# A change to a kernel

A Trainium2 kernel in raw Bass. Each change is traced through the code before it is run; then its result is given, and at the end why.

## The inputs

From the reference program:

~~~python
D_MODEL = 1024
BATCH = 1
SEQ = 512
DEPTH = 2
GRID_W = 64
CTX_LEN = 256
N_MIXERS = 4
HEAD_DIM = 64
ATTN_SCALE = HEAD_DIM ** -0.5
ROPE_THETA = 10000.0
NORM_EPS = 1e-6
Q_BLOCK = 128
N_MOD = 6
DA_HEADS = D_MODEL // (2 * HEAD_DIM)
NA_HEADS = D_MODEL // HEAD_DIM
NA_ROWS_MAX = 8
NA_COLS = 16
LRU_WIDTH = D_MODEL
LRU_BLOCK = 256
LRU_BLOCKS = LRU_WIDTH // LRU_BLOCK
LRU_CONV = 4
LRU_C = 8.0
GQA_Q_HEADS = D_MODEL // HEAD_DIM
GQA_KV_HEADS = GQA_Q_HEADS // 4
D_FF = 4 * D_MODEL
N_META = 16
BLOCK = 128
WINDOW = 128
RET_HEADS = 8
RET_QK_DIM = D_MODEL // 16
RET_V_DIM = D_MODEL // 8
ATT_Q_HEADS = 8
ATT_KV_HEADS = 2
ATT_GROUP = ATT_Q_HEADS // ATT_KV_HEADS
ATT_HEAD_DIM = D_MODEL // 16
ROPE_DIM = ATT_HEAD_DIM // 4
ROPE_THETA_2 = 500000.0
XPOS_THETA = 10000.0
D_FF_2 = 4 * D_MODEL
EPS = 1e-6
NEG_INF = -1e30
RET_QK = RET_HEADS * RET_QK_DIM
RET_V = RET_HEADS * RET_V_DIM
ATT_Q = ATT_Q_HEADS * ATT_HEAD_DIM
ATT_KV = ATT_KV_HEADS * ATT_HEAD_DIM
def setup_inputs(seed=0):
    out = dict(first_inputs(seed))
    for name, value in second_inputs(seed + 1).items():
        if name != "x":
            out[name + "_2"] = value
    return out
def setup_inputs(seed=0):
    import zlib
    import numpy as np
    out = dict(_drawn_inputs(seed))
    spreads = {}
    factors = {'norm1_g': 7.991,
     'a_q_norm_g': 8.0,
     'a_k_norm_g': 8.0,
     'a_lambda_q1': 4.96,
     'a_lambda_k1': 7.683,
     'a_lambda_q2': 4.882,
     'a_lambda_k2': 6.884,
     'a_subln_g': 3.7,
     'b_q_norm_g': 8.0,
     'b_k_norm_g': 8.0,
     'b_rpb': 23.563,
     'norm_mix_post_2': 7.536,
     'norm_ff_pre_2': 2.99,
     'norm_ff_post_2': 9.009,
     'attn_sink_2': 8.0}
    for name, (base, spread) in spreads.items():
        noise = np.random.default_rng([zlib.crc32(name.encode()), seed]).standard_normal(out[name].shape)
        drawn = base * np.exp(spread * noise) if base else spread * noise
        out[name] = jnp.asarray(drawn.astype(out[name].dtype))
    for name, factor in factors.items():
        out[name] = (out[name] * factor).astype(out[name].dtype)
    return out
~~~

## The kernel

This version passes the check below. Parts that the changes do not touch are left out, as marked.

~~~python
import itertools
from contextlib import ExitStack
import numpy as np
import concourse.bass as bass
from concourse import mybir
F32 = mybir.dt.float32
F32R = mybir.dt.float32r
ALU = mybir.AluOpType
ACT = mybir.ActivationFunctionType
AX = mybir.AxisListType.X
P = 128
D = 1024
# ... lines 13 to 33 left out
class Tokens:
# ... lines 35 to 40 left out
    def rows(self, span):
# ... lines 42 to 45 left out
    def then_inc(self, sem, value):
        return self
    def wait_ge(self, sem, value):
        return self
    def matmul(self, *a, **k):
        return self
# ... lines 52 to 58 left out
    def tick(self, sem, *events, by=1):
        if sem not in self.sems:
            self.sems[sem] = self.new("s_" + sem)
        self.count[sem] = self.count.get(sem, 0) + by
        here = (self.sems[sem], self.count[sem])
        self.newest[sem.split("_")[0]] = here
        for event in events:
            self.place[event] = here
        return self.sems[sem], by
    def at(self, *event):
        return self.place.get(event, (None, 0))
# ... lines 70 to 75 left out
    def wait_ge(self, sem, value):
        if value > self.passed.get(id(sem), 0):
            self.passed[id(sem)] = value
            self.engine.wait_ge(sem, value)
# ... lines 80 to 103 left out
class Fill:
    def __init__(self, calls, total, *pieces):
        self.pieces, self.due, self.share = [iter(p) for p in pieces], 0.0, total / calls
    def __call__(self, us=None):
        self.due += self.share if us is None else us
        while self.due > 0 and self.pieces:
            cost = next(self.pieces[0], None)
            if cost is None:
                self.pieces.pop(0)
            else:
                self.due -= cost
    def rest(self):
        self(1e9)
# ... lines 117 to 119 left out
def sweep(n, stages, fill, tail=()):
# ... lines 121 to 138 left out
        values(i)
        fill()
    return lambda: scale_out(n - 1), lambda: turn_out(n - 1)
def beside(main, side, every):
    due = 0.0
    for cost in main:
        yield cost
# ... lines 146 to 153 stand in the diff
    done = 0
    for i in range(turns):
        if done * turns < (i + 1) * pieces:
            next(side, None)
            done += 1
        yield
    yield from side
# ... lines 161 to 171 left out
def program(nc, t):
    stack = ExitStack()
    with stack:
# ... lines 175 to 202 left out
        SHARED = con("shape_constants", t["con_shared"].shape[1])
# ... lines 204 to 206 left out
        ones, pair_ones, quarters = SHARED[:, 352:353], SHARED[:, 353:355], SHARED[:, 355:357]
# ... lines 208 to 210 left out
        ROWS = con("mod_rows", 2 * P)[:, :]
        MOD = [con(f"mod{i}", 96) for i in range(2)]
# ... lines 213 to 287 left out
        tick, at, note = signals.tick, signals.at, signals.note
# ... lines 289 to 351 left out
        def mod(layer, v, k, s):
            j = 2 * (KT * v + k) + s
            return MOD[layer][:, j:j + 1]
        def source(key):
            name, i = key
            return t[name][i]
        def heads_cost(layer):
            return 2 * product_cost(q_tokens(layer)) + 2 * product_cost(ALL) + sum(cost_N(6)) + 10.0
# ... lines 360 to 372 stand in the diff
                    fill.rest()
            scale_out, turn_out = tail
            scale_out()
            fill(product_cost(q_tokens(layer), 6))
            turn_out()
            fill.rest()
        order, number, split_slot, done_with, bank_of = [], {}, {}, {}, {}
        def view_of(*job):
            return BANK[bank_of[job]]
        def tensor_program(e):
            holder, idle = [None] * 8, list(range(8))
            order.clear()
            def weight(key, split=True):
                n = len(order)
                order.append((key, split))
                number[key] = n
# ... lines 389 to 391 left out
            def take(*job):
                b = idle.pop(0)
                if holder[b] is not None:
                    e.wait_ge(*at("free", *holder[b]))
                holder[b] = job
                bank_of[job] = b
                return BANK[b]
            def close(*job):
                idle.append(bank_of[job])
# ... lines 401 to 406 left out
            def product_span(job, n, xhi, xlo, tok, span, ready, kt=KT, cols=None, k0=0):
                lo, hi = tok.spans[span]
                h, l = weight_parts(n, kt, cols)
                view = take(*job, span)
# ... lines 411 to 423 left out
                close(*job, span)
# ... lines 425 to 428 left out
            def first_products(jobs, xhi, xlo, norm, span, beside):
# ... lines 430 to 433 left out
                banks = [take(*job, span) for job, n, tok in jobs[0:2]]
# ... lines 435 to 437 left out
                for k in range(KT):
# ... lines 439 to 448 left out
                    beside(k)
                for job, n, tok in jobs[0:2]:
                    close(*job, span)
# ... lines 452 to 458 left out
            def product_N(job, weights, xhi, xlo, tiles, ready, last):
                pair, h, l = weights
                view = take(*job)
# ... lines 462 to 477 left out
                close(*job)
            def statistics(norm, span):
                e.wait_ge(*at("sum", norm, KT - 2, span))
                e.wait_ge(*at("sq", norm, KT - 1, span))
                view = take("stat", norm, span)
                for i, lo, n in norm_tokens(norm).rows(span):
# ... lines 484 to 487 left out
                close("stat", norm, span)
            def broadcast(norm, span):
                a = norm_tokens(norm).spans[span][0]
                view = take("bc", norm, span)
                e.wait_ge(*at("ri", norm, span))
                for i, lo, n in norm_tokens(norm).rows(span):
# ... lines 494 to 498 left out
            def last_product(job, key, xhi, xlo, tok, ready, new=True, **how):
                return lambda span: product_span(job, weight(key) if new and span == 0 else number[key], xhi, xlo,
                                                 tok, span, ready, **how)
            def turn(post, norm, last, fences, jobs, xhi, xlo):
# ... lines 503 to 518 left out
                if post and not free:
                    statistics(norm, 0)
                    broadcast(norm, 0)
                    close("bc", post, 0)
                    close("bc", post, 1)
                rows = post if free else norm
                def beside(k):
                    if k == 3:
                        statistics(rows, 1)
                    if k == 6:
                        broadcast(rows, 1)
                jobs = [(job, weight(key), tok) for job, key, tok in jobs]
                first_products(jobs, xhi, xlo, norm, 0, beside)
                close("bc", rows, 0)
                first_products(jobs, xhi, xlo, norm, 1, nothing)
# ... lines 534 to 548 stand in the diff
                            view = take("mod", layer, m0)
                        e.wait_ge(*at("raw", n))
                        for k in range(KT):
                            m = e.matmul(view[32 * (k % 4):32 * (k % 4) + 32, P * i:P * i + P], csp[:, k, :],
# ... lines 553 to 567 stand in the diff
                    view = take("mod0", k)
                    e.wait_ge(*at("first", k))
                    e.wait_ge(*at("cs"))
                    for i in range(2):
                        for c in range(KT):
                            m = e.matmul(view[32 * (c % 4):32 * (c % 4) + 32, P * i:P * i + P], csp[:, c, :],
                                         FIRST[2 * k + i][:, c, :], start=(c < 4), stop=(c >= 4))
                    m.then_inc(*tick("pe_mod", ("modp0", k)))
                    return view
                def columns_of(k, view):
                    e.wait_ge(*at("shared"))
                    e.wait_ge(*at("rows0", k))
                    for i in range(2):
                        m = e.matmul(view[:, 256 + 2 * i:258 + 2 * i], FIRST_ROWS[k % 2][:, P * i:P * i + P], quarters,
                                     start=True, stop=True)
                    m.then_inc(*tick("pe_mod", ("modq0", k)))
                    close("mod0", k)
                view = rows(0)
                for k in range(KT):
                    behind = view
                    if k + 1 < KT:
                        view = rows(k + 1)
# ... lines 590 to 595 left out
                close("bc", norm, 0)
                close("bc", norm, 1)
            def project_heads(layer, g, w, ready):
# ... lines 599 to 601 left out
                def finish(hh, kind):
# ... lines 603 to 605 left out
                    if (hh, kind) == (0, 0):
                        stat.append(take("hs", layer, g))
# ... lines 608 to 611 left out
                    if layer == 0:
                        job = ("rot", layer, g, hh, kind)
                        view = take(*job)
# ... lines 615 to 617 left out
                        close(*job)
# ... lines 619 to 629 left out
                for part in range(3):
                    yield from product_N(("v", layer, g, part), weights, H_HI, H_LO, (2 * P * part, 2 * P * part + P),
                                         ready, part == 2)
                    if part == 0:
                        finish(*before)
                        close("hs", layer, g)
                        yield 1.5
                for hh in range(2):
                    e.wait_ge(*at("hi48", layer, g))
                    for span, (a, _) in enumerate(ALL.spans):
                        job = ("ks", layer, g, hh, span)
                        view = take(*job)
# ... lines 642 to 648 left out
                        close(*job)
                    yield 2.0
                note("pe", "projected", layer, g, "pe")
            def diff_units(g, fill, tail):
                b = g % 2
                def score(i):
# ... lines 655 to 660 left out
                    upper = take("s", 0, g, i, 0)
                    if qt < 4:
                        both = take("s", 0, g, i, 2)
                        scores(upper, 0, 0, N_LAT).then_inc(*tick("pe_scoreu", ("s", 0, g, i, 0)))
                        scores(both[:, 256:512], 1, N_LAT, N_ALL).then_inc(*tick("pe_scorel", ("half", 0, g, i)))
                        lower = take("s", 0, g, i, 1)
# ... lines 667 to 669 left out
                    else:
                        lower = take("s", 0, g, i, 1)
                        scores(upper, 0, N_LAT, N_ALL).then_inc(*tick("pe_scoreu", ("s", 0, g, i, 0)))
                        scores(lower, 1, N_LAT, N_ALL).then_inc(*tick("pe_scorel", ("s", 0, g, i, 1)))
                def expo(i):
                    for part in range(3 if DIFF[i][1] < 4 else 2):
                        close("s", 0, g, i, part)
                def turn_weights(i):
                    e.wait_ge(*at("w", 0, g, i))
                    for part, kts in enumerate((range(first_key(DIFF[i][1]) // P, 4), range(4, 6))):
                        if kts:
                            job = ("t", 0, g, i, part)
                            view = take(*job)
# ... lines 683 to 686 left out
                            close(*job)
                def values(i):
                    hh, qt = DIFF[i]
                    kts = range(first_key(qt) // P, 6)
                    view = take("o", 0, g, i)
# ... lines 692 to 697 left out
                def turn_out(i):
                    close("o", 0, g, i)
                    view = take("ot", 0, g, i)
                    e.wait_ge(*at("out", 0, g, i))
                    e.transpose(view[:, 0:P], ON[i % 2], ident).then_inc(*tick("pe_value", ("ot", 0, g, i)))
                    close("ot", 0, g, i)
# ... lines 704 to 706 left out
            def near_units(g, fill, tail):
                b = g % 2
                def score(i):
                    tt, qt = NEAR[i]
                    e.wait_ge(*at("kd", 1, g, 1))
                    views = [take("s", 1, g, i, s) for s in range(2)]
# ... lines 713 to 720 left out
                    for s in range(2):
                        close("s", 1, g, i, s)
                def turn_weights(i):
                    for s in range(2):
                        view = take("t", 1, g, i, s)
# ... lines 726 to 729 left out
                        close("t", 1, g, i, s)
                def values(i):
                    tt, qt = NEAR[i]
                    view = take("o", 1, g, i)
# ... lines 734 to 742 left out
                    close("o", 1, g, i)
# ... lines 744 to 746 left out
            def attention_layer(layer, side):
# ... lines 748 to 758 left out
                attention_groups(layer, count, units, lambda h: project_heads(layer, h, w, ready), side, split_heads, output_part)
# ... lines 760 to 768 left out
            def mlp(name, xhi, xlo, hid, tok, ends, w1, w2, ready, side=()):
                side = iter(side)
                def hidden(q):
                    return lambda k: (("mh", name, q, k), ("ml", name, q, k))
                for q in range(4):
                    if q:
                        note("pe", "quarter", name, q, "pe")
                    for m in range(KT):
                        if q or m >= TURN:
                            run(product_T(("w1", name, q, m), (w1, KT * q + m), xhi, xlo, tok, ready))
                            next(side, None)
# ... lines 780 to 782 left out
                    for m in range(KT if q < 3 else KT - TURN):
                        run(product_T(("w2", name, q, m), (w2, KT * q + m), hid[0], hid[1], tok, hidden(q)))
                        next(side, None)
                run(side)
# ... lines 787 to 792 left out
            def rotate(job, x, perm, copied, tok):
                e.wait_ge(*copied)
                e.wait_ge(*at("tables"))
                for span, (lo, hi) in enumerate(tok.spans):
                    view = take(*job, span)
                    e.matmul(view[:, 0:hi - lo], perm, x[:, lo:hi], start=True, stop=True).then_inc(
                        *tick("pe_row", (*job, span)))
                    close(*job, span)
            def hybrid_layer(layer):
# ... lines 802 to 819 left out
                def ret_scores(g, span):
# ... lines 821 to 824 left out
                    for j, (k0, nk) in enumerate(ROW_TILES):
                        views = [take("rs", layer, g, span, j, s) for s in range(2)]
# ... lines 827 to 831 left out
                        for s in range(2):
                            close("rs", layer, g, span, j, s)
                def ret_values(g, span):
                    lo, hi = tok.spans[span]
                    e.wait_ge(*at("rvd", layer, g, 2))
                    for s in range(2):
                        job = ("ro", layer, g, span, s)
                        view = take(*job)
# ... lines 840 to 844 left out
                        close(*job)
                def ret_statistics(g, span):
                    a = tok.spans[span][0]
                    view = take("rst", layer, g, span)
                    for s in range(2):
                        e.wait_ge(*at("rsq", layer, g, span, s))
                        for t_, (_, lo, n) in enumerate(tok.rows(span)):
# ... lines 852 to 854 left out
                    close("rst", layer, g, span)
                def ret_broadcast(g, span):
                    a = tok.spans[span][0]
                    e.wait_ge(*at("rvp", layer, g, span))
                    for s in range(2):
                        job = ("rb", layer, g, span, s)
                        view = take(*job)
                        for t_, (_, lo, n) in enumerate(tok.rows(span)):
# ... lines 863 to 866 left out
                        close(*job)
# ... lines 868 to 887 left out
                for g in range(4):
                    fill = Fill(6, 2 * product_cost(HYBRID) + sum(cost_N(5)) + 1.0, ret_project(g + 1)) if g < 3 else \
                        Fill(6, 4 * product_cost(tok), *(gate_retention(m_) for m_ in range(4)))
# ... lines 891 to 904 left out
                for part, tiles in enumerate((ROW_TILES[0:4], ROW_TILES[4:5])):
                    job = ("wvt", layer, part)
                    view = take(*job)
# ... lines 908 to 910 left out
                    close(*job)
                fill = Fill(3 * len(units) + 1, 7 * product_cost(tok) + 3.0, win_project(1, 2, 3),
                            *(gate_retention(m_) for m_ in range(4, KT)))
                def score(i):
# ... lines 915 to 919 left out
                    views = [take("s", 2, layer, i, s) for s in range(2)]
# ... lines 921 to 929 left out
                    for s in range(2):
                        close("s", 2, layer, i, s)
                def turn_weights(i):
                    _, nq, ts, _ = geometry(units[i][1])
                    for s in range(2):
                        view, x = take("t", 2, layer, i, s), WS[i % 2][s][0:nq]
# ... lines 936 to 940 left out
                        close("t", 2, layer, i, s)
                def values(i):
                    _, nq, ts, _ = geometry(units[i][1])
                    view = take("o", 2, layer, i)
# ... lines 945 to 954 left out
                    close("o", 2, layer, i)
# ... lines 956 to 994 left out
        def scalar_program(e):
            split_to = [0]
            def split_ahead(job_weight):
                i, ahead, n = job_weight, LOOK, job_weight
                while ahead and i + 1 < len(order) and i + 1 < n + N_RAW:
                    i += 1
                    ahead -= order[i][1]
                split_up_to(i)
            def split_up_to(i):
                while split_to[0] <= i and split_to[0] < len(order):
                    n = split_to[0]
                    split_to[0] += 1
                    if order[n][1]:
# ... lines 1008 to 1012 left out
                        e.activation(whi[s % N_SPLIT][:, 0:kt, :], raw[n % N_RAW][:, 0:kt, :], ACT.Copy).then_inc(
                            *tick("act_split", ("hi", n)))
            by_slot = {s: n for n, s in split_slot.items()}
            def product_T(key, tok, evacuate=None, kt=KT):
                split_ahead(number[key])
# ... lines 1018 to 1021 left out
            def product_N(key, tiles):
                split_ahead(number[key])
# ... lines 1024 to 1044 left out
            def high(norm, k, span, hhi):
                lo, hi = norm_tokens(norm).spans[span]
                if norm[0] == "ff":
                    e.wait_ge(*at("px", norm_before[norm], k, span))
                    e.activation(hhi[:, k, lo:hi], x_hyb(k)[:, lo:hi], ACT.Copy,
# ... lines 1050 to 1053 left out
                if norm[0] in ("n1", "n2"):
                    m = e.activation(hhi[:, k, lo:hi], SCR[:, k % 2, lo:hi], ACT.Identity,
                                     bias=mod(norm[1], 0 if norm[0] == "n1" else 3, k, stream(lo)))
                else:
                    m = e.activation(hhi[:, k, lo:hi], SCR[:, k % 2, lo:hi], ACT.Copy)
                m.then_inc(*tick("act_norm", ("hh", norm, k, span)))
            def turn(post, norm, count, last, splits, hhi):
# ... lines 1061 to 1063 left out
                for i in range(count):
                    if i in splits:
                        split_up_to(number[splits[i]])
# ... lines 1067 to 1081 left out
            def first_norm():
# ... lines 1083 to 1094 left out
                def high(k):
                    e.wait_ge(*at("nt", norm, k))
                    for s, (a, b) in enumerate(ALL.spans):
                        m = e.activation(H_HI[:, k, a:b], SCR[:, k % 2 * 4, a:b], ACT.Identity, bias=mod(0, 0, k, s))
                    m.then_inc(*tick("act_norm", ("hh", norm, k, 0), ("hh", norm, k, 1)))
                for k in range(KT):
                    e.wait_ge(*at("modp0", k))
                    if k > 1:
                        e.wait_ge(*at("modq0", k - 2))
                    e.activation(FIRST_ROWS[k % 2], view_of("mod0", k)[:, 0:2 * P], ACT.Copy).then_inc(
                        *tick("act_mod", ("rows0", k)))
                    if k == 3:
                        split_ahead(0)
                    if k:
# ... lines 1109 to 1127 stand in the diff
                b = g % 2
                before = False
                for hh in range(2):
                    for kind in range(2):
                        def evacuate(span, lo, hi):
                            job = ("qk", layer, g, hh, kind, span)
                            view = view_of(*job)
                            e.wait_ge(*at("prod", *job))
                            for other in OTHERS:
                                e.wait_ge(*at("units", layer, g - 2, other))
                            e.activation(QK[b][:, 2 * kind + hh, lo:hi], view[:, 0:hi - lo], ACT.Copy,
# ... lines 1139 to 1148 left out
                for part in range(3):
# ... lines 1150 to 1155 left out
                    if layer == 1 and part < 2:
                        r = (slice(HD, P), slice(0, HD))[part]
                        e.activation(V_EDGE[b][r], tiles[r], ACT.Copy)
                    e.activation(V[b][:, 2 * part:2 * part + 2, :], tiles, ACT.Copy).then_inc(
# ... lines 1160 to 1164 left out
            def diff_units(g, fill, tail):
# ... lines 1166 to 1190 left out
                def turn_weights(i):
                    e.wait_ge(*(at("o", 0, g, i - 1) if i else at("o", 0, g - 1, 11)))
                    for part, (a, c) in enumerate(ALL.spans):
                        if a >= first_key(DIFF[i][1]):
                            job = ("t", 0, g, i, part)
                            e.wait_ge(*at(*job))
                            e.activation(WT[:, a:c], view_of(*job)[:, 0:c - a], ACT.Copy).then_inc(
# ... lines 1198 to 1203 left out
                def turn_out(i):
# ... lines 1205 to 1208 left out
                    e.activation(OT[:, k, P * qt:P * qt + P], view_of("ot", 0, g, i)[:, 0:P], ACT.Copy,
# ... lines 1210 to 1214 left out
            def near_units(g, fill, tail):
# ... lines 1216 to 1221 left out
                def turn_weights(i):
                    e.wait_ge(*(at("o", 1, g, i - 1) if i else at("o", 1, g - 1, 7)))
                    for s in range(2):
                        job = ("t", 1, g, i, s)
                        e.wait_ge(*at(*job))
                        e.activation(NWT[s], view_of(*job), ACT.Copy).then_inc(
                            *tick("act_attn", ("wt", 1, g, i, s), ("free", *job)))
                def turn_out(i):
# ... lines 1230 to 1232 left out
                    e.activation(OT[:, k, 0:N_LAT].rearrange("p (r c) -> p c r", c=GRID_W)[:, 16 * qt:16 * qt + 16, :],
                                 view_of("o", 1, g, i)[:, 0:P].rearrange("p (c r) -> p c r", r=8), ACT.Copy).then_inc(
# ... lines 1235 to 1238 left out
            def attention_layer(layer, side):
# ... lines 1240 to 1242 left out
                def head_split(k):
                    e.wait_ge(*at("projected", layer, 3, "pe"))
                    e.wait_ge(*at("head", layer, k))
                    e.activation(H_HI[:, k, 0:tok.n], OT[:, k, 0:tok.n], ACT.Copy).then_inc(
# ... lines 1247 to 1255 left out
                attention_groups(layer, count, units, lambda h: project_heads(layer, h, w), side, split_heads, output_part)
# ... lines 1257 to 1259 left out
                split_ahead(number[wo2, 0])
# ... lines 1261 to 1265 left out
            def mlp(name, hid, tok, ends, w1, w2, finish, side=()):
                side = iter(side)
                a, n = tok.spans[0][0], tok.n
                for q in range(4):
                    for m in range(KT):
                        j = m % 2
                        first = q == 0 and m < TURN
                        split_ahead(number[w1, KT * q + m])
# ... lines 1274 to 1282 left out
                        e.activation(hid[0][:, m, a:n], SCR[:, 2 + j, a:n], ACT.Copy).then_inc(
                            *tick("act_mlp", ("mh", name, q, m)))
                        if not first:
                            next(side, None)
                    for m in range(KT if q < 3 else KT - TURN):
                        split_ahead(number[w2, KT * q + m])
                        for span in range(len(tok.spans)):
                            finish(q, m, span)
                        next(side, None)
                run(side)
                split_ahead(number[w2, KT * 4 - TURN])
# ... lines 1294 to 1304 left out
            def hybrid_layer(layer):
# ... lines 1306 to 1308 left out
                def ret_project(g):
                    b = g % 2
                    for kind, dst, sc in ((0, RQ, SCALE), (1, RK, 1.0)):
                        def evacuate(span, lo, hi):
# ... lines 1313 to 1316 left out
                            e.activation(dst[:, b, lo:hi], view_of(*job)[:, 0:hi - lo], ACT.Copy, scale=sc).then_inc(
# ... lines 1318 to 1344 left out
                def ret_out(g, span):
                    lo, hi = tok.spans[span]
                    for s in range(2):
                        job = ("ro", layer, g, span, s)
                        e.wait_ge(*at(*job))
                        e.activation(OR[:, 2 * g + s, lo:hi], view_of(*job)[:, 0:hi - lo], ACT.Copy).then_inc(
# ... lines 1351 to 1363 left out
                split_up_to(number[w_in, 9])
# ... lines 1365 to 1367 left out
                for g in range(4):
                    fill = Fill(6, 2 * product_cost(HYBRID) + sum(cost_N(5)) + 1.0, ret_project(g + 1)) if g < 3 else \
                        Fill(6, 4 * product_cost(tok), *(gate_retention(m_) for m_ in range(4)))
# ... lines 1371 to 1374 left out
                def win_project(*tiles):
                    for i in tiles:
                        x, of = (AQ[:, i, :], tok) if i < 4 else (AK, HYBRID)
                        def evacuate(span, lo, hi):
                            job = ("win", layer, i, span)
                            e.wait_ge(*at("prod", *job))
                            e.activation(x[:, lo:hi], view_of(*job)[:, 0:hi - lo], ACT.Copy).then_inc(
# ... lines 1382 to 1386 left out
                def evacuate_v(span, lo, hi):
                    job = ("wv", layer, span)
                    e.wait_ge(*at("prod", *job))
                    e.activation(OA[:, 3, lo:hi], view_of(*job)[:, 0:hi - lo], ACT.Copy).then_inc(
# ... lines 1391 to 1393 left out
                e.activation(AV[:, 0:4, :], view_of("wvt", layer, 0).rearrange("p (j c) -> p j c", c=P),
                             ACT.Copy).then_inc(*tick("act_proj", ("free", "wvt", layer, 0)))
                e.wait_ge(*at("wvt", layer, 1))
                e.activation(AV[0:N_META, 4, :], view_of("wvt", layer, 1)[0:N_META, 0:P], ACT.Copy).then_inc(
                    *tick("act_proj", ("wvd", layer), ("free", "wvt", layer, 1)))
                fill = Fill(3 * len(units) + 1, 7 * product_cost(tok) + 3.0, win_project(1, 2, 3),
# ... lines 1400 to 1411 left out
                def turn_weights(i):
# ... lines 1413 to 1415 left out
                    for s in range(2):
                        view, to = view_of("t", 2, layer, i, s), WWT[s]
                        e.wait_ge(*at("t", 2, layer, i, s))
                        e.activation(to[:, 0:P * len(ts)].rearrange("p (j c) -> p j c", c=P)[:, :, 0:nq],
                                     view[:, 0:P * len(ts)].rearrange("p (j c) -> p j c", c=P)[:, :, 0:nq], ACT.Copy)
                        e.activation(to[0:N_META, 384:384 + nq], view[0:N_META, 384:384 + nq], ACT.Copy).then_inc(
                            *tick("act_attn", ("wt", 2, layer, i, s), ("free", "t", 2, layer, i, s)))
                def turn_out(i):
# ... lines 1424 to 1426 left out
                    e.activation(OA[:, pr, q0:q0 + nq], view_of("o", 2, layer, i)[:, 0:nq], ACT.Copy).then_inc(
# ... lines 1428 to 1432 left out
                for m_ in range(KT):
                    e.activation(OR_HI[:, m_, first:], OR[:, m_, first:], ACT.Copy).then_inc(*tick("act_split", ("rh", layer, m_)))
                for m_ in range(4):
                    e.activation(OA_HI[:, m_, first:], OA[:, m_, first:], ACT.Copy).then_inc(*tick("act_split", ("ah", layer, m_)))
# ... lines 1437 to 1451 left out
                for k in range(KT):
                    e.activation(U_HI[:, k, first:], OR[:, k, first:], ACT.Copy).then_inc(*tick("act_split", ("xh", layer, k)))
                w_mo, w1 = f"w_mix_o{layer}", f"w_ff1_{layer}"
                def mixed(m_, span):
# ... lines 1456 to 1458 left out
                    e.activation(MO[:, m_, lo:hi], view_of(*job)[:, 0:hi - lo], ACT.Copy).then_inc(
                        *tick("act_mix", ("mo", layer, m_, span), ("free", *job)))
                    square(("mix", layer), m_, span, MO[:, m_, :], "mo", layer, m_)
                for m_ in range(KT - TURN):
                    split_ahead(number[w_mo, m_])
                    for span in range(2):
                        mixed(m_, span)
                split_ahead(number[w_mo, KT - TURN])
# ... lines 1467 to 1469 left out
                def finish(q, m, span):
                    lo, hi = tok.spans[span]
                    if q == 0:
                        job = ("w2", ("ffn", layer), q, m, span)
                        e.wait_ge(*at("prod", *job))
                        e.activation(OR[:, m, lo:hi], view_of(*job)[:, 0:hi - lo], ACT.Copy).then_inc(
# ... lines 1476 to 1511 left out
        def vector_program(e):
            split_to = [0]
            def split_ahead(n):
                i, ahead, last = n, LOOK, n + N_RAW
                while ahead and i + 1 < len(order) and i + 1 < last:
                    i += 1
                    ahead -= order[i][1]
                split_up_to(i)
# ... lines 1520 to 1530 left out
            def product_T(key, tok, evacuate=None, kt=KT):
                split_ahead(number[key])
# ... lines 1533 to 1536 left out
            def product_N(key, tiles):
                split_ahead(number[key])
# ... lines 1539 to 1543 left out
            def mean_square(norm, span):
                rows, view = norm_tokens(norm).rows(span), view_of("stat", norm, span)
# ... lines 1546 to 1551 left out
                for part in ([rows[0:1], rows[1:]] if rows[0][2] < P else [rows]):
# ... lines 1553 to 1559 left out
            def guard(layer):
                norm, m = ("ff", layer), None
                tiles = [row for span in range(2) for row in norm_tokens(norm).rows(span)]
                for span in range(2):
# ... lines 1564 to 1566 left out
                    for i, _, n in norm_tokens(norm).rows(span):
# ... lines 1568 to 1574 left out
            def normalise(norm, span):
# ... lines 1576 to 1584 left out
                def low(k):
# ... lines 1586 to 1589 left out
                    if block:
                        m = e.scalar_tensor_tensor(
                            out=hlo[:, k, lo:hi], in0=tmp, scalar=mod(layer, 0 if name == "n1" else 3, k, s), in1=high,
# ... lines 1593 to 1633 left out
            def turn(post, norm, count, last, splits):
# ... lines 1635 to 1640 left out
                for i in range(count):
# ... lines 1642 to 1647 left out
                    if i in splits and i + 1 < count:
                        split_up_to(number[splits[i]])
# ... lines 1650 to 1664 left out
                        next(tiles)
                mean_square(post if free else norm, 1)
                if count - 1 in splits:
                    split_up_to(number[splits[count - 1]])
                run(tiles)
                run(post_norm(post, 1, norm) if free else normalise(norm, 1))
            def modulation(layer, m_from, m_to, by_pairs):
# ... lines 1672 to 1693 stand in the diff
                    e.wait_ge(*at("sq", norm, k))
                    e.wait_ge(*at("sum", norm, k - 1))
                    e.tensor_tensor(SCR[:, 5, :], SCR[:, 5, :], SCR[:, 3 + k % 2, :], ALU.add).then_inc(
                        *tick("dve_norm", ("sum", norm, k), ("sum", norm, k, 0), ("sum", norm, k, 1)))
                for span in range(2):
                    mean_square(norm, span)
                e.wait_ge(*at("lam3"))
# ... lines 1701 to 1711 left out
                def low(k):
                    e.wait_ge(*at("hh", norm, k, 1))
                    for s, (a, b) in enumerate(ALL.spans):
                        m = e.scalar_tensor_tensor(
                            out=H_LO[:, k, a:b], in0=SCR[:, k % 2 * 4, a:b], scalar=mod(0, 0, k, s),
                            in1=H_HI[:, k, a:b].bitcast(F32), op0=ALU.add, op1=ALU.subtract)
                    m.then_inc(*tick("dve_norm", ("hl", norm, k, 0), ("hl", norm, k, 1)))
                for k in range(KT):
                    e.wait_ge(*at("modq0", k))
                    e.tensor_tensor(ms[:, :, k, :], view_of("mod0", k)[:, 256:260].rearrange("p (v s) -> p v s", v=2),
                                    bias[:, :, k:k + 1].to_broadcast([P, 2, 2]), ALU.add).then_inc(
                        *tick("dve_mod", ("modd", 0, k), ("free", "mod0", k)))
                    e.wait_ge(*at("modd", 0, k))
                    e.tensor_scalar(GS[:, 2 * k:2 * k + 2], ms[:, 1, k, :], 1.0, vec("norm1", k), ALU.add,
                                    ALU.mult).then_inc(*tick("dve_mod", ("gs0", k)))
# ... lines 1727 to 1739 left out
                split_ahead(0)
            def gain_scale(norm):
# ... lines 1742 to 1745 left out
                e.wait_ge(*at("modd", layer, KT * (v + 1) - 1))
# ... lines 1747 to 1754 left out
            def add_residual(layer, v, k, job, span, a, b, events, *earlier):
                e.wait_ge(*at("modd", layer, KT * v + KT - 1))
                e.wait_ge(*at(*earlier))
                e.wait_ge(*at("prod", *job, span))
                e.scalar_tensor_tensor(out=x_all(k, b)[:, a:b], in0=view_of(*job, span)[:, 0:b - a],
                                       scalar=mod(layer, v, k, stream(a)), in1=x_all(k, b)[:, a:b], op0=ALU.mult,
# ... lines 1761 to 1902 left out
            def attention_layer(layer, side):
# ... lines 1904 to 1922 left out
                attention_groups(layer, count, units, lambda h: project_heads(layer, h, w), side, split_heads, output_part)
# ... lines 1924 to 1926 left out
                split_ahead(number[wo2, 0])
# ... lines 1928 to 1933 left out
            def mlp(name, hid, tok, w1, w2, finish, side=()):
                side = iter(side)
                a, n = tok.spans[0][0], tok.n
                for q in range(4):
                    for m in range(KT):
                        split_ahead(number[w1, KT * q + m])
# ... lines 1940 to 1949 left out
                        if q or m >= TURN:
                            next(side, None)
                        if (name[0], q, m) == ("ffn", 1, 0):
                            guard(name[1])
                    for m in range(KT if q < 3 else KT - TURN):
                        split_ahead(number[w2, KT * q + m])
                        for span in range(len(tok.spans)):
                            finish(q, m, span, tok)
                        next(side, None)
                run(side)
                split_ahead(number[w2, KT * 4 - TURN])
# ... lines 1961 to 1982 left out
            def hybrid_layer(layer):
# ... lines 1984 to 1986 left out
                def centre_values(g, part, rows, nj):
# ... lines 1988 to 1996 left out
                    e.scalar_tensor_tensor(
                        out=RV[g % 2][0:rows, 2 * part:2 * part + nj, :].rearrange("p j (s c) -> p (j s) c", s=2),
                        in0=sums.unsqueeze(2).to_broadcast([rows, 2 * nj, P]), scalar=-1.0 / P, in1=v, op0=ALU.mult,
                        op1=ALU.add).then_inc(*tick("dve_proj", ("rvd", layer, g, part), ("free", *job)))
                def ret_project(g):
# ... lines 2002 to 2004 left out
                    for part, rows, nj in ((0, P, 2), (1, P, 2), (2, N_META, 1)):
                        yield from product_N((w_in, 8 + 2 * g), nj)
                        centre_values(g, part, rows, nj)
# ... lines 2008 to 2050 left out
                def ret_variance(g, span):
                    rows = tok.rows(span)
# ... lines 2053 to 2056 left out
                    for n, c in [(N_META, slice(0, 1)), (P, slice(1, 3))] if len(rows) == 3 else [(P, slice(0, 2))]:
# ... lines 2058 to 2089 left out
                split_up_to(number[w_in, 9])
# ... lines 2091 to 2093 left out
                for g in range(4):
                    fill = Fill(6, 2 * product_cost(HYBRID) + sum(cost_N(5)) + 1.0, ret_project(g + 1)) if g < 3 else \
                        Fill(6, 4 * product_cost(tok), *(gate_retention(m_) for m_ in range(4)))
# ... lines 2097 to 2111 left out
                fill = Fill(3 * len(units) + 1, 7 * product_cost(tok) + 3.0, win_project(1, 2, 3),
# ... lines 2113 to 2178 left out
                for m_ in range(KT - TURN + 1):
                    split_ahead(number[f"w_mix_o{layer}", m_])
# ... lines 2181 to 2220 left out
        def pool_program(e):
# ... lines 2222 to 2234 left out
            def inverse_rms(norm, span):
                rows = norm_tokens(norm).rows(span)
                c = slice(rows[0][0], rows[-1][0] + 1)
# ... lines 2238 to 2248 left out
            def turn(post, norm, count):
# ... lines 2250 to 2271 left out
                    return
                odd = norm[0] not in ("n1", "n2")
                for k in (1, 3) if odd else ():
                    odd_low(norm, k, 0)
                inverse_rms(norm, 1)
                for span, ks in ((0, (5, 7)), (1, (1, 3, 5, 7))) if odd else ():
                    for k in ks:
# ... lines 2279 to 2286 stand in the diff
                turned = [("xr", layer, g - 1, 1, 1)]
                def finish(hh, kind):
                    if layer == 0:
                        e.wait_ge(*at("axial"))
                        e.wait_ge(*at("xq", layer, g, hh, kind))
                        e.wait_ge(*at(*turned[0]))
                        e.tensor_tensor(SCR2[:, 512:1024], QK[b][:, 2 * kind + hh, 0:N_LAT], AXC, ALU.mult).then_inc(
# ... lines 2294 to 2311 left out
                for c, cost in zip((0, 12, 24, 36), cost_N(4)):
# ... lines 2313 to 2315 left out
                    yield cost
# ... lines 2317 to 2366 left out
            def attention_layer(layer, side):
# ... lines 2368 to 2376 left out
                attention_groups(layer, count, units, lambda h: project_heads(layer, h), side, split_heads, output_part)
# ... lines 2378 to 2380 left out
            def hybrid_layer(layer):
# ... lines 2382 to 2414 left out
                for g in range(4):
                    fill = Fill(6, 2 * product_cost(HYBRID) + sum(cost_N(5)) + 1.0, ret_project(g + 1)) if g < 3 else \
                        Fill(6, 4 * product_cost(tok), *(gate_retention(m_) for m_ in range(4)))
# ... lines 2418 to 2436 left out
                fill = Fill(3 * len(units) + 1, 7 * product_cost(tok) + 3.0, win_project(1, 2, 3),
# ... lines 2438 to 2556 left out
def shape_constants():
# ... lines 2558 to 2578 left out
    quarters = (i[:, None] % 32 == np.arange(2)[None, :]).astype(f)
# ... lines 2580 to 2604 left out
def layout(a):
# ... lines 2606 to 2609 left out
    rows = lambda x: np.ascontiguousarray(x.reshape(-1, KT, P).transpose(2, 1, 0))
# ... lines 2611 to 2625 left out
        out[f"w_mod{i}"] = tiles_of(a["w_mod"][i])
# ... lines 2627 to 2650 left out
~~~

## The check

Each version is built for the chip and then run in the instruction-level simulator with its race detector on. The run must end, and the outputs must be finite and agree with the reference within bounds. A version can fail by a data race, a semaphore race, a deadlock, NaN or inf, wrong values, a read of memory that it has not written, or a refusal by the build. The simulator fills memory that was never written with NaN and refuses most reads of bytes that still belong to an earlier tile.

## Change 1, to the kernel above

~~~diff
--- before.py
+++ after.py
@@ -146,8 +146,6 @@
         due += cost
         if due >= every:
             due -= every
-            yield from itertools.islice(side, 1)
-            yield from itertools.islice(main, 1)
             yield from itertools.islice(side, 1)
     yield from side
 def paced(side, pieces, turns):
@@ -360,13 +358,13 @@
         def attention_groups(layer, n, units, heads, side, splits, output):
             tail, side = (), iter(side)
             for g in range(4):
-                cost = (layer == 0) * (8 * 0.7 + 4 * 0.2)
+                cost = (layer == 0) * 4 * 1.6
                 if g < 3:
                     fill = Fill(3 * n + 1, heads_cost(layer) + cost,
-                                beside(heads(g + 1), itertools.islice(side, 8), heads_cost(layer) / 4.5))
+                                beside(heads(g + 1), itertools.islice(side, 4), heads_cost(layer) / 4.5))
                 else:
                     out = KT * product_cost(q_tokens(layer), 6)
-                    fill = Fill(3 * n + 1, out + cost, splits(), itertools.islice(side, 2),
+                    fill = Fill(3 * n + 1, out + cost, splits(), itertools.islice(side, 1),
                                 beside(output(), side, out / 3.5))
                 tail = units(g, fill, tail)
                 if g < 3:
@@ -534,15 +532,19 @@
                 close("bc", rows, 1)
             def modulation(layer, m_from, m_to, by_pairs):
                 def turn_rows(m0):
-                    view = view_of("mod", layer, m0)
+                    view = take("modc", layer, m0)
                     e.wait_ge(*at("rows", layer, m0))
                     for i in range(2):
-                        m = e.matmul(view[:, 256 + 2 * i:258 + 2 * i], ROWS[:, P * i:P * i + P], quarters,
+                        m = e.matmul(view[:, 2 * i:2 * i + 2], ROWS[:, P * i:P * i + P], quarters,
                                      start=True, stop=True)
                     m.then_inc(*tick("pe_mod", ("modq", layer, m0)))
-                    close("mod", layer, m0)
+                    close("modc", layer, m0)
                 for m0 in range(m_from, m_to, 2):
+                    if m0 > m_from and by_pairs:
+                        turn_rows(m0 - 2)
                     for i in range(2):
+                        if m0 > m_from and i and not by_pairs:
+                            turn_rows(m0 - 2)
                         n = weight((f"w_mod{layer}", m0 + i), split=False)
                         w = raw[n % N_RAW]
                         if i == 0:
@@ -553,15 +555,11 @@
                                          w[:, k, :], start=(k < 4), stop=(k >= 4))
                         m.then_inc(*tick("pe_mod", ("modp", layer, m0 + i)))
                         done_with[n] = ("modp", layer, m0 + i)
-                        if i == 0 and m0 > m_from and not by_pairs:
-                            turn_rows(m0 - 2)
+                        if i:
+                            close("mod", layer, m0)
                         if i or not by_pairs:
-                            yield 1.4 if by_pairs else 0.8
-                    if by_pairs:
-                        turn_rows(m0)
-                        yield 0.2
-                if not by_pairs:
-                    turn_rows(m_to - 2)
+                            yield 1.6 if by_pairs else 0.8
+                turn_rows(m_to - 2)
             def first_norm():
                 norm = ("n1", 0)
                 def rows(k):
@@ -1109,19 +1107,15 @@
                         high(k - 1)
                 high(KT - 1)
             def modulation(layer, m_from, m_to, by_pairs):
-                def copy(m0):
-                    e.wait_ge(*at("modp", layer, m0 + 1))
-                    e.wait_ge(*(at("modq", layer, m0 - 2) if m0 else at("modq", layer - 1, 46)))
-                    e.activation(ROWS, view_of("mod", layer, m0)[:, 0:2 * P], ACT.Copy).then_inc(
-                        *tick("act_mod", ("rows", layer, m0)))
                 for m0 in range(m_from, m_to, 2):
                     for i in range(2):
                         split_ahead(number[f"w_mod{layer}", m0 + i])
                         if i or not by_pairs:
-                            yield 1.4 if by_pairs else 0.8
-                    copy(m0)
-                    if by_pairs:
-                        yield 0.2
+                            yield 1.6 if by_pairs else 0.8
+                    e.wait_ge(*at("modp", layer, m0 + 1))
+                    e.wait_ge(*(at("modq", layer, m0 - 2) if m0 else at("modq", layer - 1, 46)))
+                    e.activation(ROWS, view_of("mod", layer, m0)[:, 0:2 * P], ACT.Copy).then_inc(
+                        *tick("act_mod", ("rows", layer, m0), ("free", "mod", layer, m0)))
             def project_heads(layer, g, w):
                 tok = {0: q_tokens(layer), 1: ALL}
                 gains = ("a_q", "a_k") if layer == 0 else ("b_q", "b_k")
@@ -1672,22 +1666,18 @@
                 def add_bias(m0):
                     e.wait_ge(*at("modq", layer, m0))
                     e.tensor_tensor(MOD[layer][:, 2 * m0:2 * m0 + 4].rearrange("p (m s) -> p m s", s=2),
-                                    view_of("mod", layer, m0)[:, 256:260].rearrange("p (m s) -> p m s", s=2),
+                                    view_of("modc", layer, m0)[:, 0:4].rearrange("p (m s) -> p m s", s=2),
                                     vec("b_mod", 48 * layer + m0, 2).unsqueeze(2).to_broadcast([P, 2, 2]),
                                     ALU.add).then_inc(
-                        *tick("dve_mod", ("modd", layer, m0 + 1), ("free", "mod", layer, m0)))
+                        *tick("dve_mod", ("modd", layer, m0 + 1), ("free", "modc", layer, m0)))
                 for m0 in range(m_from, m_to, 2):
                     for i in range(2):
                         split_ahead(number[f"w_mod{layer}", m0 + i])
-                        if i == 0 and m0 > m_from and not by_pairs:
-                            add_bias(m0 - 2)
                         if i or not by_pairs:
-                            yield 1.4 if by_pairs else 0.8
-                    if by_pairs:
-                        add_bias(m0)
-                        yield 0.2
-                if not by_pairs:
-                    add_bias(m_to - 2)
+                            yield 1.6 if by_pairs else 0.8
+                    if m0 > m_from:
+                        add_bias(m0 - 2)
+                add_bias(m_to - 2)
             def first_norm():
                 norm = ("n1", 0)
                 for k in range(1, KT - 1):
@@ -2279,8 +2269,7 @@
                         odd_low(norm, k, span)
             def modulation(m_from, m_to):
                 for m0 in range(m_from, m_to, 2):
-                    yield 1.4
-                    yield 0.2
+                    yield 1.6
             def project_heads(layer, g):
                 tok = {0: q_tokens(layer), 1: ALL}
                 b = g % 2
~~~

### Trace

1. The hunks, in order.
 - `beside`: one `islice(side, 1)` per trigger; it was side, main, side.
 - `attention_groups`: cost `4 * 1.6` = 6.4 (before, `8 * 0.7 + 4 * 0.2` = 6.4), `islice(side, 4)` for 8, `islice(side, 1)` for 2.
 - Tensor `modulation`: the column product moves to a new PSUM job `("modc", layer, m0)`, columns 0:4. `("mod", layer, m0)` closes right after the products of i = 1. `turn_rows(m0 - 2)` runs in the next pair.
 - Scalar `modulation`: the copy to `ROWS` follows the yield and now ticks `("free", "mod", layer, m0)`.
 - Vector `modulation`: `add_bias` reads `modc`, frees `modc`, and runs one pair later.
 - Pool `modulation`: one yield of 1.6 per pair.

2. Piece counts. Per group g < 3 there were 8 pieces and there are now 4, one for each pair. In group 3 the first slice goes from 2 to 1. All engines with a `modulation` generator in the printed lines yield 1.6 once per pair under `by_pairs`, so the engines stay aligned in their piece numbers. The calls that choose `by_pairs` are left out, but the attention cost of four pieces of 1.6, and pool's generator with one piece per pair, match only the paired form.

3. Operands. `view[:, 2 * i:2 * i + 2]` for i = 0, 1 writes fp32 columns 0 to 3 of one bank over all partitions, both matmuls with `start=True`. The second clears written-bits of the first but not its data, as the Trainium skill's PSUM page has it, and nothing accumulates there afterwards. `add_bias` reads columns 0:4 of the same job after `modq`. VectorE may read PSUM. These bytes are all written before the read, under the right name.

4. `ROWS` is a single buffer. Could the copy for m0 overwrite it while the column product of m0 - 2 reads it? The scalar copy waits `at("modq", layer, m0 - 2)`, ticked by the last matmul of `turn_rows(m0 - 2)`. That line closes the question. The vector's `e.wait_ge(*at("modq", layer, m0))` orders its read likewise.

5. Trips of the tensor generator, paired, with m_from = a. Call 1: `take("mod", layer, a)`, products for a and a+1, `close("mod", layer, a)`, yield. Call 2: `turn_rows(a)` takes and closes `modc`, then mod for a+2 is taken, filled and closed, yield. A middle call repeats call 2. Exhaustion runs `turn_rows(m_to - 2)`. At most two banks are held by this generator, and none is held across a paired yield. So `idle.pop(0)` on an empty list is no more likely than before.

6. Trips of the scalar generator. Call 1: two `split_ahead`, yield. Call 2: wait modp(a+1), copy for a, tick `("free", "mod", layer, a)`, two `split_ahead`, yield. Thus the bank that tensor call 1 returned to `idle` is freed only in scalar call 2. `yield from itertools.islice(side, 1)` calls `next(side)` once and does not resume the generator after its yield, so the copy really waits for the next trigger.

7. Trips of the vector generator. Call 1: splits, yield. Call 2: resumes with m0 = a, so `m0 > m_from` is false; splits, yield. Call 3: `add_bias(a)`, which ticks `("free", "modc", layer, a)`. Tensor closed that bank in call 2. Both banks are therefore returned one whole piece before the engine that frees them gets there.

8. How long is a piece in layer 0's attention? `Fill(3 * n + 1, ...)`: `DIFF` ends at index 11 (`at("o", 0, g - 1, 11)`), so n = 12 and there are 37 calls. A trigger comes each `heads_cost(layer) / 4.5` of main cost, and the piece itself costs 1.6. With H for the heads cost, (H/4.5 + 1.6) / ((H + 6.4)/37) is between 8.2 and 9.3 calls, at about three calls a unit: nearly three units.

9. Takes per unit. For qt < 4: `s` parts 0, 2 and 1, `t` part 0 (first key permitting) and part 1, `o`, `ot`: 6 or 7. For qt of 4 or more: two `s`, one `t`, `o`, `ot`: 5. So at least 13 takes fall between call 1 and call 2, before any taken by head products.

10. The queue `idle` is first in, first out over eight banks. After `close("mod", layer, a)` that bank stands last, so it comes up again after at most seven more takes. `take` then finds `holder[b]` = ("mod", layer, a) and emits `e.wait_ge(*at("free", *holder[b]))`. TensorE stops there, within one to one and a half units after call 1.

11. Can ScalarE still reach its call 2? Its own main work before then is printed in `turn_weights(i)`: it waits `at("o", 0, g, i - 1)` and `at(*job)` for the `t` jobs, both raised by TensorE for each unit. Some units in this window lie beyond the blocked take. ScalarE must pass these waits before it reaches the copy, which stands behind them in its program, and TensorE waits for the copy. The cycle is closed: TensorE's take needs the free of mod(a), that free follows `turn_weights` of a later unit in scalar order, and that needs a later tensor instruction.

12. Was this loop shut before the change? There `close("mod", layer, m0)` stood in `turn_rows`, in the same second step in which scalar ran `copy(m0)` and vector ran `add_bias(m0)`. The bank stayed out of `idle` over the gap. Both halves of that arrangement are gone.

13. The unpaired form: tensor closes mod in call 2 and scalar frees it in call 3, with one product between them in `mlp`. That is a few takes, short of a full turn of `idle`. The `modc` bank goes from tensor call 4 to vector call 5, also one product. No cycle shows here.

14. The same check for `modc` in pairs gives a second cycle of the same kind from tensor call 2 to vector call 3. The vector's per-unit lines are left out, so this one rests on less; the first does not need it.

15. Weighing: data, order and operands of the new reads hold up. The early return of the mod bank makes TensorE wait, in layer 0's first attention group, on a scalar copy that lies behind waits on TensorE itself. This depends on program order rather than timing, so it should occur on every schedule. The forecast is a deadlock.

Verdict before the run: it deadlocks (chance of passing: 7 in 100).

### Result

The version deadlocked.

~~~text
DeadlockException: Deadlock detected!
simulate(): machine quiescent with 40 timeline(s) still parked — deadlock:
  core 0 I-28238: parked on SemWait { wait: SyncWait { sync_type: semaphore, id: 106, ant_name: Some("s_pe_value"), wait_mode: sem_ge_imm, wait_value: Some(4), wait_reg: None }, receive_overhead_ns: 8 }
  core 0 I-33285: parked on SemWait { wait: SyncWait { sync_type: semaphore, id: 103, ant_name: Some("s_pe_scoreu"), wait_mode: sem_ge_imm, wait_value: Some(9), wait_reg: None }, receive_overhead_ns: 7 }
  core 0 I-39882: parked on SemWait { wait: SyncWait { sync_type: semaphore, id: 112, ant_name: Some("s_act_attn"), wait_mode: sem_ge_imm, wait_value: Some(23), wait_reg: None }, receive_overhead_ns: 35 }
[cut]
~~~

## Trying a fix

Steps 10 and 11 found it: `s_pe_value` at 4 is an early-unit output that TensorE still owes, likely ScalarE's wait; the owners of `s_pe_scoreu` 9 and `s_act_attn` 23 are unnamed, and the rest is cut. Step 14's `modc` needs the same repair: free in the closing piece.

~~~diff
--- before.py
+++ after.py
@@ -1111,10 +1111,11 @@
                     for i in range(2):
                         split_ahead(number[f"w_mod{layer}", m0 + i])
+                        if i:
+                            e.wait_ge(*at("modp", layer, m0 + 1))
+                            e.wait_ge(*(at("modq", layer, m0 - 2) if m0 else at("modq", layer - 1, 46)))
+                            e.activation(ROWS, view_of("mod", layer, m0)[:, 0:2 * P], ACT.Copy).then_inc(
+                                *tick("act_mod", ("rows", layer, m0), ("free", "mod", layer, m0)))
                         if i or not by_pairs:
                             yield 1.6 if by_pairs else 0.8
-                    e.wait_ge(*at("modp", layer, m0 + 1))
-                    e.wait_ge(*(at("modq", layer, m0 - 2) if m0 else at("modq", layer - 1, 46)))
-                    e.activation(ROWS, view_of("mod", layer, m0)[:, 0:2 * P], ACT.Copy).then_inc(
-                        *tick("act_mod", ("rows", layer, m0), ("free", "mod", layer, m0)))
             def project_heads(layer, g, w):
                 tok = {0: q_tokens(layer), 1: ALL}
@@ -1674,8 +1675,8 @@
                     for i in range(2):
                         split_ahead(number[f"w_mod{layer}", m0 + i])
+                        if i and m0 > m_from:
+                            add_bias(m0 - 2)
                         if i or not by_pairs:
                             yield 1.6 if by_pairs else 0.8
-                    if m0 > m_from:
-                        add_bias(m0 - 2)
                 add_bias(m_to - 2)
             def first_norm():
~~~

ScalarE now frees `mod` in the piece whose products fill it, and VectorE frees `modc` in the piece of its column product, in both forms. No bank stays held across a paired yield. `ROWS` keeps its `modq` wait, already behind an earlier copy. The new risk is that ScalarE waits on TensorE within that piece; a free lagging in left-out lines could still close a loop. A pass is likely. Chance of passing: 85 in 100.

The patched version passed the check.

The pass confirms that freeing `mod` and `modc` in the piece that closes them ends the deadlock (the patched version was not run on a chip). It cures the fault and keeps the separate `modc` job, but gives up the piece of distance that change 1 left between TensorE's products and ScalarE's copy, and between the column product and VectorE's `add_bias`. Neither hunk was run alone, so the `modc` cycle is unproven. Giving `s_pe_value` to ScalarE rests on left-out lines. None of the three printed waits is on `s_act_mod`, which the free of `mod` raises, so TensorE's side of the cycle is read from `take` and not from the messages.

## Why change 1 failed

A bank may go back to `idle` only where the engine that frees it does not first wait, directly or through another engine, on TensorE work placed after the next take of that bank. The rule comes from `take` and the first-in, first-out queue. Before the change, `close` in `turn_rows` shared a piece with `add_bias`. A chip would hang too (not run there): the Trainium skill's page on debugging hangs lists unsatisfiable semaphore waits as a cause.

The trace in hindsight. Steps 6, 10 and 11 decided it, and the cycle they give holds. Step 8's range of 8.2 to 9.3 calls recounts correctly for any positive heads cost. The second cycle of step 14 is not in the patched version, where `add_bias(a)` runs in vector call 2; both frees were moved in one patch, so neither cycle was run alone. Step 2 inferred the paired form from costs because the calls are left out, and steps 8 and 14 rest partly on left-out unit lines. Step 13's view of the unpaired form is not settled by this deadlock.

To carry over. When several engine programs are interleaved by generators and a change moves a bank's return or its freeing copy across a `yield`, count by piece where each engine closes and frees the bank. If the free comes a piece later, compare the takes in between with the length of the idle queue, and see whether the freeing engine waits before its free on TensorE work behind the take that reaches the bank.
